# A change to a kernel

A Trainium2 kernel in Tile for eight cores. Each change is traced through the code before it is run; then its result is given, and at the end why.

## The inputs

From the reference program:

~~~python
D_MODEL = 1024
BATCH = 1
SEQ = 1024
DEPTH = 1
D_MIX = D_MODEL
CONV_WIDTH = D_MIX // 2
CONV_K = 3
ATTN_HEADS = 8
HEAD_DIM = 64
ATTN_WIDTH = ATTN_HEADS * HEAD_DIM
IDX_HEADS = 8
IDX_DIM = 64
TOPK_MAX = 256
Q_BLOCK = 128
GROUP_DIM = 64
N_GROUPS = D_MIX // GROUP_DIM
NORM_EPS = 1e-6
NEG_INF = -1e30
IN_SPLIT_SIZES = (CONV_WIDTH, CONV_WIDTH, CONV_WIDTH, CONV_WIDTH,
                  ATTN_WIDTH, ATTN_WIDTH, ATTN_WIDTH, ATTN_WIDTH,
                  IDX_HEADS * IDX_DIM, IDX_DIM, IDX_HEADS)
IN_COLS = sum(IN_SPLIT_SIZES)
kernel_name = "hybrid_shortconv_dsa_alibi_adaln"
_drawn_inputs = setup_float32
def setup_float32(seed: int = 0) -> dict:
    key = jax.random.key(0)
    ks = jax.random.split(key, 12)
    f32 = jnp.float32
    x = jax.random.normal(ks[0], (BATCH, SEQ, D_MODEL), f32)
    c = jax.random.normal(ks[1], (BATCH, D_MODEL), f32)
    w_ada = jax.random.normal(ks[2], (DEPTH, D_MODEL, 3 * D_MODEL), f32) * (0.5 * D_MODEL ** -0.5)
    b_ada = jax.random.normal(ks[3], (DEPTH, 3 * D_MODEL), f32) * 0.02
    w_in = jax.random.normal(ks[4], (DEPTH, D_MODEL, IN_COLS), f32) * (D_MODEL ** -0.5)
    conv_w = jax.random.normal(ks[5], (DEPTH, CONV_K, CONV_WIDTH), f32) * (CONV_K ** -0.5)
    conv_b = jax.random.normal(ks[6], (DEPTH, CONV_WIDTH), f32) * 0.02
    idx_k_gain = 1.0 + 0.02 * jax.random.normal(ks[7], (DEPTH, IDX_DIM), f32)
    idx_k_bias = 0.02 * jax.random.normal(ks[8], (DEPTH, IDX_DIM), f32)
    mix_norm_gain = 1.0 + 0.02 * jax.random.normal(ks[9], (DEPTH, D_MIX), f32)
    w_out = jax.random.normal(ks[10], (DEPTH, D_MIX, D_MODEL), f32) * (D_MIX ** -0.5)
    final_gain = 1.0 + 0.02 * jax.random.normal(ks[11], (D_MODEL,), f32)
    return {"x": x, "c": c, "w_ada": w_ada, "b_ada": b_ada, "w_in": w_in,
            "conv_w": conv_w, "conv_b": conv_b, "idx_k_gain": idx_k_gain,
            "idx_k_bias": idx_k_bias, "mix_norm_gain": mix_norm_gain,
            "w_out": w_out, "final_gain": final_gain}
def setup_float32(seed=0):
    import zlib
    import numpy as np
    out = dict(_drawn_inputs(seed))
    spreads = {}
    factors = {'conv_b': 8.0,
     'idx_k_gain': 4.777,
     'idx_k_bias': 5.523,
     'mix_norm_gain': 8.0,
     'final_gain': 2.824}
    for name, (base, spread) in spreads.items():
        noise = np.random.default_rng([zlib.crc32(name.encode()), seed]).standard_normal(out[name].shape)
        drawn = base * np.exp(spread * noise) if base else spread * noise
        out[name] = __import__('jax').numpy.asarray(drawn.astype(out[name].dtype))
    for name, factor in factors.items():
        out[name] = (out[name] * factor).astype(out[name].dtype)
    return out
def setup_inputs():
    return {k: jnp.asarray(v).astype(jnp.bfloat16) for k, v in setup_float32(0).items()}
~~~

## The kernel

This version passes the check below.

~~~python
from contextlib import ExitStack
import numpy as np
from statistics import NormalDist
import ml_dtypes
from concourse import bass, mybir
from concourse.replica_groups import get_cc_xor_peer_info
A = mybir.AluOpType
F = mybir.ActivationFunctionType
BF = mybir.dt.bfloat16
F32 = mybir.dt.float32
X = mybir.AxisListType.X
SH = ("core_a", "core_b", "hbm")
NB = ml_dtypes.bfloat16
WIN = 24
K = 256
TG = K - WIN / 2 - 0.5
SECANT_AT = (1, 3, 4)
STEPS = [0.9, 0.6, 0.9, 0.5, 0.5]
SLOW, FAST = 0.3, 2.0
NIT = len(STEPS) + 1
def input_shard_spec():
    return {
        "w_ada": (None, None, SH),
        "b_ada": (None, SH),
        "conv_w": (None, None, SH),
        "conv_b": (None, SH),
        "w_out": (None, SH, None),
        "mix_norm_gain": (None, SH),
    }
def _consts():
    i = np.arange(128)
    j, t = i // 16, i % 16
    mats = [np.eye(128, dtype=np.float32)]
    for d in (1, 2):
        same = np.zeros((128, 128), np.float32)
        prev = np.zeros((128, 128), np.float32)
        wrap = np.zeros((128, 128), np.float32)
        for p in range(128):
            if t[p] >= d:
                same[p - d, p] = 1
            else:
                tt = t[p] - d + 16
                prev[16 * j[p] + tt, p] = 1
                if j[p] > 0:
                    wrap[16 * (j[p] - 1) + tt, p] = 1
        mats += [same, prev, wrap]
    mats = np.stack(mats, 1).astype(NB)
    slopes = np.array([2.0 ** -(h + 1) for h in range(8)])
    s = np.arange(1024)
    kaug = np.zeros((4, 8, 1024), np.float32)
    kaug[0] = slopes[:, None] * (s // 8 * 8)
    kaug[1] = slopes[:, None] * (s % 8)
    kaug[2:] = 1.0
    caus = np.zeros((8, 128, 1024), np.float32)
    qaug = np.zeros((8, 4, 8, 128), np.float32)
    NS = 8 + WIN + 1
    scal = np.zeros((8, 128, NS), np.float32)
    for r in range(8):
        q = 128 * j + 16 * r + t
        tie = -(s + 0x1F00).astype(np.uint16).view(NB).astype(np.float32)
        caus[r] = np.where(s[None] <= q[:, None], tie[None], -1e30)
        caus[r, 0:64, 512:] = 0.0
        qaug[r, 0:2] = 1.0
        qaug[r, 2] = -slopes[:, None] * (q // 8 * 8)
        qaug[r, 3] = -slopes[:, None] * (q % 8)
        for p in range(128):
            n = q[p] + 1.0
            z = NormalDist().inv_cdf(1 - TG / n) if n > TG + 1 else -2.2
            z = min(max(z, -2.2), 2.5)
            act = q[p] >= K
            scal[r, p, 0] = z if act else 0.0
            scal[r, p, 1] = 1.0 / (n * NormalDist().pdf(z))
            scal[r, p, 2] = 0.0 if act else -1e20
            scal[r, p, 3] = min(n, K)
            scal[r, p, 8:] = -999.0
            if act:
                scal[r, p, 9:] = K - np.arange(1, WIN + 1) - TG
            else:
                scal[r, p, 8] = n - TG
    return mats, kaug.astype(NB), caus.astype(NB), qaug.astype(NB), scal
def kernel(tc, ins, outs):
    nc = tc.nc
    G = [list(range(8))]
    V, P, C, PE, SY = nc.vector, nc.gpsimd, nc.scalar, nc.tensor, nc.sync
    mats_n, kaug_n, caus_n, qaug_n, scal_n = _consts()
    NS = scal_n.shape[-1]
    mats_d = nc.inline_tensor(mats_n, name="cmats")
    kaug_d = nc.inline_tensor(kaug_n, name="ckaug")
    caus_d = nc.inline_tensor(caus_n, name="ccaus")
    qaug_d = nc.inline_tensor(qaug_n, name="cqaug")
    scal_d = nc.inline_tensor(scal_n, name="cscal")
    x, c, w_ada, b_ada, w_in = ins["x"], ins["c"], ins["w_ada"], ins["b_ada"], ins["w_in"]
    pid = nc.partition_id()
    def after(ins_, dep, sync=True):
        cls = mybir.DependencyClass.Sync if sync else mybir.DependencyClass.NoSync
        tc.add_manual_dep(ins_.ins, dep.ins.name, mybir.DependencyInfo(cls, mybir.DependencyReason.DATA), reason="order")
    with tc.sbuf_pool(name="sb", bufs=1) as sb, tc.sbuf_pool(name="wk", bufs=6) as wk, \
            tc.psum_pool(name="ps", bufs=6) as psp, tc.psum_pool(name="pp", bufs=2) as ppp, \
            ExitStack() as stack, \
            tc.manual_schedule(engines={mybir.EngineType.DVE, mybir.EngineType.Pool, mybir.EngineType.SP, mybir.EngineType.PE, mybir.EngineType.Activation}):
        T = lambda shape, dt, name, tag=None: sb.tile(shape, dt, name=name, tag=tag or name)
        PS = lambda name, shape=[128, 512], dt=F32: psp.tile(shape, dt, name=name, tag="s")
        PO = lambda name, shape=[128, 512], dt=F32: ppp.tile(shape, dt, name=name, tag="o")
        stg = T([11, 128], BF, "stg")
        SY.dma_start(out=stg[0:8], in_=c[0].rearrange("(k p) -> k p", p=128))
        mats = T([128, 7, 128], BF, "mats")
        SY.dma_start(out=mats[:, 0], in_=mats_d[:, 0])
        SY.dma_start(out=stg[8:11], in_=b_ada[0].rearrange("(k p) -> k p", p=128))
        wada = T([128, 8, 384], BF, "wada")
        wav = w_ada[0].rearrange("(k p) n -> p k n", p=128)
        SY.dma_start(out=wada[:, 0:5], in_=wav[:, 0:5])
        SY.dma_start(out=wada[:, 5:8], in_=wav[:, 5:8])
        xo = T([128, 1024], BF, "xo")
        xv = x[0].rearrange("(j r t) d -> j r t d", j=8, r=8)
        SY.dma_start(out=xo[:], in_=xv[:, bass.ds(pid, 1)])
        widx = T([128, 8, 584], BF, "widx")
        wiv = w_in[0].rearrange("(k p) n -> p k n", p=128)[:, :, 4096:4680]
        SY.dma_start(out=widx[:, :, 512:584], in_=wiv[:, :, 512:584])
        SY.dma_start(out=widx[:, 0:4, 0:512], in_=wiv[:, 0:4, 0:512])
        wtail = SY.dma_start(out=widx[:, 4:8, 0:512], in_=wiv[:, 4:8, 0:512])
        stg2 = T([2, 128], BF, "stg2")
        for n, nm in enumerate(("idx_k_gain", "idx_k_bias")):
            SY.dma_start(out=stg2[n:n + 1].rearrange("o (a b) -> o a b", a=2), in_=ins[nm][0:1, :].unsqueeze(1).broadcast_to([1, 2, 64]))
        scal = T([128, NS], F32, "scal")
        SY.dma_start(out=scal[:], in_=scal_d[bass.ds(pid, 1)].rearrange("o p f -> (o p) f"))
        wcol = T([128, 8, 8, 64], BF, "wcol")
        order = [4, 5, 6, 7, 0, 1, 2, 3]
        wv = w_in[0].rearrange("(k p) n -> p k n", p=128)[:, :, 0:4096].rearrange("p k (g r c) -> p k g r c", g=8, r=8)
        def load_w(n):
            return SY.dma_start(out=wcol[:, :, n], in_=wv[:, :, order[n], bass.ds(pid, 1)].rearrange("p k o c -> p k (o c)"))
        load_w(0), load_w(1)
        wo = T([128, 1024], BF, "wo")
        gcv = T([128, 1], BF, "gcv")
        caus = T([128, 1024], BF, "caus")
        SY.dma_start(out=caus[:], in_=caus_d[bass.ds(pid, 1)].rearrange("o p f -> (o p) f"))
        SY.dma_start(out=wo[:], in_=ins["w_out"][0])
        SY.dma_start(out=gcv[:], in_=ins["mix_norm_gain"][0].unsqueeze(1))
        ident = mats[:, 0]
        wrm = T([128, 512], BF, "wrm")
        P.memset(wrm[:], 0.0)
        ones = T([128, 128], BF, "ones")
        P.memset(ones[:], 1.0)
        nhalf = T([128, 8], F32, "nhalf")
        P.memset(nhalf[:], -0.5)
        phalf = T([128, 1], F32, "phalf")
        P.memset(phalf[:], 0.5)
        S = T([128, 1024], F32, "S")
        P.memset(S[0:64, 512:1024], -1e30)
        vst = T([128, 8, 65], BF, "vst")
        P.memset(vst[:, :, 64:65], 1.0)
        tm = T([128, WIN + 1], F32, "tm")
        P.memset(tm[:, 0:1], -1e29)
        Pt = T([128, 8, 8, 128], BF, "Pt")
        oall = [T([128, 7, 512], BF, f"oall{q}") for q in range(2)]
        for o in oall:
            V.memset(o[:], 0.0)
        md = T([128, 8, 3], F32, "md")
        kia = T([128, 8, 2, 128], BF, "kia")
        halls = [T([128, 8, 4, 128], BF, f"hall{q}") for q in range(2)]
        kall = T([68, 8, 1024], BF, "kall")
        qall = T([68, 8, 128], BF, "qall")
        vall = T([128, 8, 8, 65], BF, "vall")
        yrc = T([128, 8, 64], BF, "yrc")
        yra = T([64, 8, 128], BF, "yra")
        wout = T([128, 8, 1024], BF, "wout")
        cc = stack.enter_context(tc.collective(replica_groups=G, sems=10, shared_outs=[
            md[:], kia[:], halls[0][:], halls[1][:], kall[:], qall[:], vall[:], yra[:], yrc[:], wout[:]]))
        nsem = iter(cc.sems)
        def gather(dst, src):
            sem = next(nsem)
            inc = cc.remote_dma_broadcast_einops(dst, src, remote_sem=sem, repeat="R p f -> S p R f")
            return lambda: cc.wait_inc(sem, inc, acquire=[dst])
        def alltoall(dst, src):
            sem = next(nsem)
            inc = cc.remote_dma_broadcast_einops(dst, src, remote_sem=sem, rearrange="R p S f -> S p R f")
            return lambda: cc.wait_inc(sem, inc, acquire=[dst])
        def warm(n, rhs, lhs=None):
            d = PS("wrmp")
            for i in range(n):
                PE.matmul(d[:], ones[:] if lhs is None else lhs, rhs, start=True, stop=True)
        for j in range(1, 8):
            P.memset(Pt[:, j, :, 0:16 * j], 0.0)
        warm(4, wrm[:])
        pt = PS("pt", [128, 11], BF)
        PE.transpose(pt[:], stg[:], ident[0:11, 0:11])
        th8 = T([128, 8], F32, "th8")
        C.activation(out=th8[:], in_=pt[:, 0:8], func=F.Tanh, scale=0.5)
        ca32 = T([128, 8], F32, "ca32")
        V.scalar_tensor_tensor(out=ca32[:], in0=th8[:], scalar=1.0, in1=pt[:, 0:8], op0=A.add, op1=A.mult)
        ca = T([128, 8, 2], BF, "ca")
        V.tensor_copy(out=ca[:, :, 0], in_=ca32[:])
        V.tensor_tensor(out=ca[:, :, 1], in0=ca32[:], in1=ca[:, :, 0], op=A.subtract)
        bT = T([128, 3], F32, "bT")
        V.tensor_copy(out=bT[:], in_=pt[:, 8:11])
        idf = T([128, 128], F32, "idf")
        P.tensor_copy(out=idf[:], in_=ident)
        sq = T([128, 1024], BF, "sq")
        st1 = T([128, 8], F32, "st1")
        C.activation(out=sq[:, 0:512], in_=xo[:, 0:512], func=F.Square, accum_out=st1[:, 0:1])
        V.scalar_tensor_tensor(out=sq[:, 512:1024], in0=xo[:, 512:1024], scalar=1.0, in1=xo[:, 512:1024], op0=A.mult, op1=A.mult, accum_out=st1[:, 6:7])
        warm(4, wrm[:], ident)
        pm = PS("pm", [128, 3, 2])
        for g in range(3):
            for k in range(8):
                PE.matmul(pm[:, g], wada[:, k, 128 * g:128 * g + 128], ca[:, k], start=(k == 0), stop=(k == 7))
        mod = T([128, 3], F32, "mod")
        V.scalar_tensor_tensor(out=bT[:], in0=pm[:, :, 0], scalar=0.5, in1=bT[:], op0=A.mult, op1=A.add)
        modi = V.scalar_tensor_tensor(out=mod[:], in0=pm[:, :, 1], scalar=0.5, in1=bT[:], op0=A.mult, op1=A.add)
        after(wtail, modi)
        gather(md[:], mod[:])()
        mdv = md[:].rearrange("p a b -> p (a b)")
        warm(9, xo[:, 0:512])
        def rstd_of(dst, src, inv_n, w, E=V):
            E.tensor_scalar(out=dst, in0=src, scalar1=inv_n, scalar2=1e-6, op0=A.mult, op1=A.add)
            P.tensor_tensor(out=dst, in0=dst, in1=nhalf[:, 0:w], op=A.pow)
        V.tensor_tensor(out=st1[:, 0:1], in0=st1[:, 0:1], in1=st1[:, 6:7], op=A.add)
        rstd_of(st1[:, 1:2], st1[:, 0:1], 1.0 / 1024, 1)
        rd = T([128, 2, 128], BF, "rd")
        V.tensor_scalar(out=rd[:, 0], in0=ident, scalar1=st1[:, 1:2], scalar2=None, op0=A.mult)
        V.scalar_tensor_tensor(out=rd[:, 1], in0=ident, scalar=st1[:, 1:2], in1=rd[:, 0], op0=A.mult, op1=A.subtract)
        sc1 = T([128, 8], F32, "sc1")
        hhi = T([128, 8, 128], BF, "hhi")
        hlo = T([128, 8, 128], BF, "hlo")
        h32 = T([128, 8, 128], F32, "h32")
        pxs = []
        for kk in range(2):
            for nm in ("pxA", "pxV"):
                px = PS(nm, [128, 4, 128])
                pxs.append(px)
                for k in range(4):
                    for u in range(2):
                        PE.matmul(px[:, k], xo[:, 512 * kk + 128 * k:512 * kk + 128 * k + 128], rd[:, u], start=(u == 0), stop=(u == 1))
        V.tensor_scalar(out=sc1[:], in0=mdv[:, 8:16], scalar1=1.0, scalar2=None, op0=A.add)
        for k in range(8):
            pxA, pxV = pxs[2 * (k // 4)], pxs[2 * (k // 4) + 1]
            C.activation(out=hhi[:, k], in_=pxA[:, k % 4], func=F.Identity, scale=sc1[:, k:k + 1], bias=mdv[:, k:k + 1])
            V.tensor_scalar(out=h32[:, k], in0=pxV[:, k % 4], scalar1=sc1[:, k:k + 1], scalar2=mdv[:, k:k + 1], op0=A.mult, op1=A.add)
            if k % 2:
                (V if k == 7 else P).tensor_tensor(out=hlo[:, k - 1:k + 1], in0=h32[:, k - 1:k + 1], in1=hhi[:, k - 1:k + 1], op=A.subtract)
            if k == 3:
                hw0 = gather(halls[0][:].rearrange("p r k i -> p r (k i)"), hhi[:, 0:4].rearrange("p k i -> p (k i)"))
        pkw = PS("pkw", [128, 72])
        pqi = PS("pqi")
        for k in range(8):
            PE.matmul(pkw[:], hhi[:, k], widx[:, k, 512:584], start=(k == 0), stop=False)
            PE.matmul(pqi[:], hhi[:, k], widx[:, k, 0:512], start=(k == 0), stop=False)
        pt2 = PS("pt2", [128, 2], BF)
        PE.transpose(pt2[:], stg2[:], ident[0:2, 0:2])
        stT = T([128, 2], F32, "stT")
        C.copy(out=stT[:], in_=pt2[:])
        for k in range(8):
            PE.matmul(pkw[:], hlo[:, k], widx[:, k, 512:584], start=False, stop=(k == 7))
        for k in range(8):
            PE.matmul(pqi[:], hlo[:, k], widx[:, k, 0:512], start=False, stop=(k == 7))
        bn = T([128, 6], F32, "bn")
        mvv = T([128, 4], F32, "mvv")
        V.bn_stats(out=bn[:], in_=pkw[:, 0:64])
        V.bn_aggr(out=mvv[:, 0:2], in_=bn[:])
        rstd_of(mvv[:, 2:3], mvv[:, 1:2], 1.0, 1)
        wsg = T([128, 8], F32, "wsg")
        wab = T([128, 8], F32, "wab")
        V.tensor_scalar(out=wsg[:], in0=pkw[:, 64:72], scalar1=0.0, scalar2=2.0, op0=A.is_ge, op1=A.mult)
        V.tensor_scalar(out=wsg[:], in0=wsg[:], scalar1=-1.0, scalar2=None, op0=A.add)
        V.tensor_tensor(out=wab[:], in0=pkw[:, 64:72], in1=wsg[:], op=A.mult)
        kn = T([128, 2, 64], F32, "kn")
        V.tensor_scalar(out=kn[:], in0=pkw[:, 0:64].unsqueeze(1).broadcast_to([128, 2, 64]), scalar1=mvv[:, 0:1], scalar2=mvv[:, 2:3], op0=A.subtract, op1=A.mult)
        pkA = PS("pkA")
        pkV = PS("pkV")
        hown = lambda k: halls[k // 4][:, :, k % 4]
        pqk = [PO("pqk", [128, 4, 128]) for _ in range(2)]
        qkq = [(half, k) for kk in range(2) for half in range(2) for k in range(4 * kk, 4 * kk + 4)]
        def qk_some(n):
            for half, k in qkq[:n]:
                PE.matmul(pqk[half][:], wcol[:, k, 0:2].rearrange("p a b -> p (a b)"), hown(k)[:, 4 * half:4 * half + 4], start=(k == 0), stop=(k == 7))
            del qkq[:n]
        for pk in (pkA, pkV):
            PE.transpose(pk[:, 0:128], kn[:].rearrange("p a b -> p (a b)"), idf[:])
        hw0()
        qk_some(8)
        kim = T([128, 2, 128], BF, "kim")
        k32 = T([128, 128], F32, "k32")
        C.activation(out=kim[:, 0], in_=pkA[:, 0:128], func=F.Identity, scale=stT[:, 0:1], bias=stT[:, 1:2])
        V.tensor_scalar(out=k32[:], in0=pkV[:, 0:128], scalar1=stT[:, 0:1], scalar2=stT[:, 1:2], op0=A.mult, op1=A.add)
        kimi = V.tensor_tensor(out=kim[:, 1], in0=k32[:], in1=kim[:, 0], op=A.subtract)
        kw_ = gather(kia[:].rearrange("p r u i -> p r (u i)"), kim[:].rearrange("p u i -> p (u i)"))
        hw1 = gather(halls[1][:].rearrange("p r k i -> p r (k i)"), hhi[:, 4:8].rearrange("p k i -> p (k i)"))
        kw_()
        hw1()
        lw = load_w(2)
        after(lw, kimi)
        for n in (3, 5, 6, 4, 7):
            load_w(n)
        SY.dma_start(out=mats[:, 1:7], in_=mats_d[:, 1:7])
        cw = T([128, 4, 64], BF, "cw")
        SY.dma_start(out=cw[:, 0:3].rearrange("p a b -> p (a b)"), in_=ins["conv_w"][:].rearrange("o k c -> o (k c)").broadcast_to([128, 192]))
        fg = T([128, 1024], BF, "fg")
        SY.dma_start(out=fg[:], in_=ins["final_gain"][:].unsqueeze(0).broadcast_to([128, 1024]))
        SY.dma_start(out=cw[:, 3], in_=ins["conv_b"][0:1, :].broadcast_to([128, 64]))
        SY.dma_start(out=kall[64:68], in_=kaug_d[:])
        SY.dma_start(out=qall[64:68], in_=qaug_d[bass.ds(pid, 1)].rearrange("o a h i -> (o a) h i"))
        wsp = T([128, 4], F32, "wsp")
        wap = T([128, 4], F32, "wap")
        qi = T([128, 8, 2, 64], BF, "qi")
        pq3 = pqi[:].rearrange("p (h d) -> p h d", h=8)
        C.copy(out=qi[:, :, 0], in_=pq3)
        v42 = lambda ap: ap.rearrange("p (a b) -> p a b", b=2)
        V.tensor_tensor(out=qi[:, :, 1], in0=pq3, in1=qi[:, :, 0], op=A.subtract)
        for dst, src in ((wsp, wsg), (wap, wab)):
            P.tensor_copy(out=dst[64:128], in_=v42(src[64:128])[:, :, 0])
            P.tensor_copy(out=dst[0:64], in_=v42(src[64:128])[:, :, 1])
        gh = T([128, 8], BF, "gh")
        gl = T([128, 8], BF, "gl")
        P.tensor_copy(out=gh[:], in_=mdv[:, 16:24])
        P.tensor_tensor(out=gl[:], in0=mdv[:, 16:24], in1=gh[:], op=A.subtract)
        gd = T([128, 2, 8, 128], BF, "gd")
        for n, g_ in enumerate((gh, gl)):
            P.tensor_tensor(out=gd[:, n], in0=ident.unsqueeze(1).broadcast_to([128, 8, 128]), in1=g_[:].unsqueeze(2).broadcast_to([128, 8, 128]), op=A.mult)
        gcf = T([128, 1], F32, "gcf")
        P.tensor_copy(out=gcf[:], in_=gcv[:])
        gate = T([128, 1024], F32, "gate", "wada")
        wg = T([128, 1024], BF, "wg")
        def fold(half):
            hs = slice(512 * half, 512 * half + 512)
            pg = PS("pg")
            for n in range(2):
                PE.matmul(pg[:], ones[:], gd[:, n, 4 * half:4 * half + 4], start=(n == 0), stop=(n == 1))
            C.activation(out=gate[:, hs], in_=pg[:], func=F.Identity, scale=gcf[:, 0:1])
            P.tensor_tensor(out=wg[:, hs], in0=gate[:, hs], in1=wo[:, hs], op=A.mult)
        pqT = PS("pqT", [128, 8, 128], BF)
        for h in range(8):
            PE.transpose(pqT[:, h], qi[:, h].rearrange("p a b -> p (a b)"), ident)
        qiT = T([128, 8, 128], BF, "qiT")
        qiP = T([128, 4, 2, 64], BF, "qiP")
        V.tensor_copy(out=qiT[:], in_=pqT[:])
        pqT4 = pqT[:].rearrange("p (a b) i -> p a b i", b=2)
        C.copy(out=qiP[:, :, 0], in_=pqT4[:, :, 1, 64:128])
        C.copy(out=qiP[:, :, 1], in_=pqT4[:, :, 0, 64:128])
        Pk = T([128, 512], F32, "Pk")
        acc = T([128, 8], F32, "acc")
        V.memset(acc[:], 0.0)
        kiv = kia[:].rearrange("p r u (j t) -> p u j r t", t=16)
        slo, spk = [caus[:, 0:512]], [caus[:, 512:1024]]
        kT = T([64, 1024], BF, "kT")
        qT = T([64, 8, 128], BF, "qT")
        kTv = kT[:].rearrange("p (j r t) -> p r j t", j=8, r=8)
        def score(q, k4, w, acc_=None):
            ps = PS("ps")
            for u in range(2):
                PE.matmul(ps[:], q, kiv[:, u, k4:k4 + 4], start=(u == 0), stop=(u == 1))
            R = wk.tile([128, 512], F32, name="R")
            C.activation(out=R[:], in_=ps[:], func=F.Relu, scale=w, accum_out=acc_)
            return R
        def add(R, w, dst, src):
            V.scalar_tensor_tensor(out=dst, in0=R[:], scalar=w, in1=src, op0=A.mult, op1=A.add)
        lower = lambda h: score(qiT[:, h], 0, wab[:, h:h + 1], acc[:, h:h + 1])
        packed = lambda p: score(qiP[:, p].rearrange("p a b -> p (a b)"), 4, wap[:, p:p + 1])
        Sl, Su = S[:, 0:512], S[64:128, 512:1024]
        addl = lambda h, R: add(R, wsg[:, h:h + 1], Sl, Sl if h else caus[:, 0:512])
        addp = lambda p, R: add(R, wsp[:, p:p + 1], Pk[:], Pk[:] if p else caus[:, 512:1024])
        sst = T([128, 8], F32, "sst")
        j8 = T([128, 8], F32, "j8")
        XU = T([128, 512], F32, "XU", "h32")
        Sb = T([128, 1024], BF, "Sb")
        t0, zsd, inv, sd2 = sst[:, 0:1], sst[:, 1:2], sst[:, 2:3], sst[:, 3:4]
        for h in range(6):
            addl(h, lower(h))
        R6 = lower(6)
        R7 = lower(7)
        qk_some(2)
        addp(0, packed(0))
        V.scalar_tensor_tensor(out=j8[:], in0=acc[:], scalar=1.0, in1=acc[:], op0=A.mult, op1=A.mult, accum_out=sd2)
        V.scalar_tensor_tensor(out=j8[:], in0=acc[:], scalar=-1.0 / 512, in1=wsg[:], op0=A.mult, op1=A.mult, accum_out=t0)
        V.tensor_scalar(out=sd2, in0=sd2, scalar1=2.141 / 512 ** 2, scalar2=1e-30, op0=A.mult, op1=A.max)
        P.tensor_tensor(out=sd2, in0=sd2, in1=phalf[:], op=A.pow)
        qk_some(2)
        addp(1, packed(1))
        qk_some(2)
        addp(2, packed(2))
        V.tensor_tensor(out=zsd, in0=sd2, in1=scal[:, 0:1], op=A.mult)
        V.scalar_tensor_tensor(out=inv, in0=sd2, scalar=STEPS[0], in1=scal[:, 1:2], op0=A.mult, op1=A.mult)
        qk_some(2)
        addp(3, packed(3))
        C.copy(out=XU[64:128], in_=Pk[0:64])
        V.tensor_tensor(out=t0, in0=t0, in1=zsd, op=A.subtract)
        addl(6, R6)
        V.tensor_tensor(out=Su, in0=Pk[64:128], in1=XU[64:128], op=A.add)
        C.activation(out=Sb[:, 512:1024], in_=S[:, 512:1024], func=F.Identity, bias=t0)
        addl(7, R7)
        V.tensor_scalar(out=Sb[:, 0:512], in0=Sl, scalar1=t0, scalar2=None, op0=A.add)
        tk = T([128, 16], F32, "tk")
        c_ = lambda i: tk[:, i:i + 1]
        t = scal[:, 2:3]
        e, ep, cl, a_, b_, m_ = c_(0), c_(1), c_(2), c_(3), c_(4), c_(5)
        jb = T([128, 1024], BF, "jb")
        for it in range(NIT):
            ec = (e, ep)[it % 2]
            eo = (ep, e)[it % 2]
            V.tensor_scalar(out=jb[:], in0=Sb[:], scalar1=t, scalar2=-TG, op0=A.is_ge, op1=A.add, accum_out=ec)
            if it == NIT - 1:
                break
            m = STEPS[it]
            if it in SECANT_AT:
                V.tensor_scalar(out=a_, in0=ec, scalar1=b_, scalar2=1 - 1 / FAST, op0=A.mult, op1=A.min)
                V.tensor_scalar(out=a_, in0=a_, scalar1=1 - 1 / SLOW, scalar2=-1.0, op0=A.max, op1=A.add)
                V.reciprocal(out=a_, in_=a_)
                V.scalar_tensor_tensor(out=inv, in0=inv, scalar=-m, in1=a_, op0=A.mult, op1=A.mult)
            V.scalar_tensor_tensor(out=c_(7), in0=ec, scalar=inv, in1=t, op0=A.mult, op1=A.add)
            t = c_(7)
            if it + 1 in SECANT_AT:
                V.reciprocal(out=b_, in_=ec)
        tmp = T([128, 1024], F32, "tmp", "widx")
        V.scalar_tensor_tensor(out=tmp[:], in0=jb[:], scalar=-2e30, in1=S[:], op0=A.mult, op1=A.add)
        for w in range(0, WIN, 8):
            V.max(out=tm[:, 1 + w:9 + w], in_=tmp[:])
            if w + 8 < WIN:
                V.match_replace(out=tmp[:], in_to_replace=tm[:, 1 + w:9 + w], in_values=tmp[:], imm_value=-2e30)
        dth = c_(8)
        jt = T([128, WIN + 1], F32, "jt")
        V.scalar_tensor_tensor(out=jt[:], in0=scal[:, 8:NS], scalar=ec, in1=tm[:], op0=A.is_equal, op1=A.mult, accum_out=dth)
        mb = T([128, 1024], BF, "mb")
        for half in range(2):
            V.tensor_scalar(out=mb[:, 512 * half:512 * half + 512], in0=S[:, 512 * half:512 * half + 512], scalar1=dth, scalar2=None, op0=A.is_ge)
        for half in range(2):
            fold(half)
        for half in range(2):
            C.copy(out=kTv[:, 4 * half:4 * half + 4], in_=pqk[half][64:128].rearrange("p r (j t) -> p r j t", t=16))
        gather(kall[0:64], kT[:])()
        for half in range(2):
            C.mul(out=qT[:, 4 * half:4 * half + 4], in_=pqk[half][0:64], mul=0.125)
        alltoall(qall[0:64], qT[:])()
        vT = T([64, 1024], BF, "vT")
        saz = T([64, 8, 128], BF, "saz")
        nat = lambda ap, half: ap.rearrange("p r (j t) -> p j r t", t=16)[:, 4 * half:4 * half + 4]
        for half in range(2):
            pvz = PS("pvz")
            for k in range(8):
                hn = halls[k // 4][:].rearrange("p r k (j t) -> p k j r t", t=16)[:, k % 4, 4 * half:4 * half + 4]
                PE.matmul(pvz[:], wcol[:, k, 2:4].rearrange("p a b -> p (a b)"), hn, start=(k == 0), stop=(k == 7))
            C.copy(out=vT[:, 512 * half:512 * half + 512], in_=pvz[0:64])
            zin = pvz[64:128].rearrange("p (j r t) -> p j r t", r=8, t=16)
            C.activation(out=nat(saz[:], half), in_=zin, func=F.Silu)
        alltoall(yra[:], saz[:])()
        prj = T([128, 8, 4, 64], BF, "prj", "kia")
        def project(r):
            pp = PS("pp", [128, 256])
            for k in range(8):
                PE.matmul(pp[:], hown(k)[:, r], wcol[:, k, 4:8].rearrange("p a b -> p (a b)"), start=(k == 0), stop=(k == 7))
            C.copy(out=prj[:, r].rearrange("p a b -> p (a b)"), in_=pp[:])
        u = T([128, 8, 64], BF, "u")
        uw = T([128, 3, 8, 64], BF, "uw")
        szc = T([128, 8, 64], BF, "szc")
        bch = lambda ap: ap.unsqueeze(1).broadcast_to([128, 2, 64])
        def conv_in(q):
            rr = slice(2 * q, 2 * q + 2)
            C.activation(out=szc[:, rr], in_=prj[:, rr, 3], func=F.Silu)
            P.tensor_tensor(out=u[:, rr], in0=prj[:, rr, 1], in1=prj[:, rr, 2], op=A.mult)
            for n in range(3):
                P.tensor_tensor(out=uw[:, n, rr], in0=u[:, rr], in1=bch(cw[:, n]), op=A.mult)
        def logits(j):
            w = 128 - 16 * j
            for b in range(2):
                lg = PS("lg")
                for h in range(4):
                    PE.matmul(lg[:, h * w:h * w + w], kall[:, 4 * b + h, 128 * j:128 * j + 128], qall[:, 4 * b + h, 16 * j:128], start=True, stop=True)
                C.activation(out=Pt[:, j, 4 * b:4 * b + 4, 16 * j:128], in_=lg[:, 0:4 * w].rearrange("p (h w) -> p h w", h=4), func=F.Exp)
        project(0)
        pv = PS("pv", [128, 8, 64], BF)
        for j in range(8):
            PE.transpose(pv[:, j], vT[:, 128 * j:128 * j + 128], ident[0:64, 0:64])
        C.copy(out=vst[:, :, 0:64], in_=pv[:])
        gather(vall[:].rearrange("p h j d -> p h (j d)"), vst[:].rearrange("p j d -> p (j d)"))()
        gather(wout[:], wg[:])()
        for r in range(1, 8):
            project(r)
            if r % 2:
                conv_in(r // 2)
        for j in range(5):
            logits(j)
        pc = PS("pc", [128, 8, 64])
        PE.matmul(pc[:], ident, uw[:, 2], start=True, stop=False)
        PE.matmul(pc[:], ident, cw[:, 3].unsqueeze(1).broadcast_to([128, 8, 64]), start=False, stop=False)
        for dlt in (1, 2):
            b0 = 1 + 3 * (dlt - 1)
            PE.matmul(pc[:], mats[:, b0], uw[:, 2 - dlt], start=False, stop=False)
            PE.matmul(pc[:, 1:8], mats[:, b0 + 1], uw[:, 2 - dlt, 0:7], start=False, stop=False)
            PE.matmul(pc[:, 0:1], mats[:, b0 + 2], uw[:, 2 - dlt, 7:8], start=False, stop=(dlt == 2))
        for j in range(5, 8):
            logits(j)
        mT = T([128, 8, 128], BF, "mT")
        for half in range(2):
            pmT = PS("pmT", [128, 4, 128], BF)
            for j in range(4):
                PE.transpose(pmT[:, j], mb[:, 512 * half + 128 * j:512 * half + 128 * j + 128], ident)
            if half == 0:
                C.copy(out=mT[:, 0:4], in_=pmT[:])
            else:
                V.tensor_copy(out=mT[:, 4:8], in_=pmT[:])
        pcs = T([128, 8, 64], F32, "pcs", "Pk")
        C.copy(out=pcs[:], in_=pc[:])
        lnj = T([128, 1], F32, "lnj")
        C.activation(out=lnj[:], in_=phalf[:], func=F.Sqrt)
        epsb = T([128, 1], F32, "epsb")
        P.memset(epsb[:], 1e-6)
        yc = T([128, 8, 64], F32, "yc")
        yq = T([128, 8, 64], F32, "yq", "caus")
        gs = T([128, 8], F32, "gs")
        P.tensor_tensor(out=yc[:], in0=pcs[:], in1=prj[:, :, 0], op=A.mult)
        for g in range(8):
            C.activation(out=yq[:, g], in_=yc[:, g], func=F.Square, accum_out=gs[:, g:g + 1])
        C.activation(out=gs[:], in_=gs[:], func=F.Sqrt, scale=1.0 / 64, bias=epsb[:])
        ys = T([128, 8, 64], F32, "ys", "tmp2")
        P.tensor_tensor(out=ys[:], in0=yc[:], in1=szc[:], op=A.mult)
        pcnt = PS("pcnt", [128, 32])
        for j in range(8):
            PE.matmul(pcnt[:, 0:1], mT[:, j], ones[:, 0:1], start=(j == 0), stop=(j == 7))
        chk = T([128, 17], BF, "chk")
        po = [PO("po", [128, 4, 65]) for _ in range(2)]
        for b in range(2):
            PE.matmul(po[b][:].rearrange("p a b -> p (a b)"), ones[:], wrm[:, 0:260], start=True, stop=False)
        o2 = T([128, 8, 64], F32, "o2")
        sm = T([128, 8], F32, "sm")
        go = T([128, 8], F32, "go")
        y2 = T([128, 8, 64], BF, "y2")
        for j in range(8):
            V.tensor_tensor(out=Pt[:, j, :, 16 * j:128], in0=Pt[:, j, :, 16 * j:128], in1=mT[:, j, 16 * j:128].unsqueeze(1).broadcast_to([128, 8, 128 - 16 * j]), op=A.mult)
            for h in range(8):
                PE.matmul(po[h // 4][:, h % 4], Pt[:, j, h], vall[:, h, j], start=False, stop=(j == 7 and h % 4 == 3))
            if j == 4:
                V.reciprocal(out=gs[:], in_=gs[:])
                P.tensor_tensor(out=szc[:], in0=ys[:], in1=gs[:].unsqueeze(2).broadcast_to([128, 8, 64]), op=A.mult)
                alltoall(yrc[:], szc[:])()
                stack.close()
                c2 = stack.enter_context(tc.collective(replica_groups=G, sems=2, shared_outs=[o[:] for o in oall]))
        C.activation(out=o2[:, 0:4], in_=po[0][:, :, 0:64], func=F.Square)
        C.activation(out=o2[:, 4:8], in_=po[1][:, :, 0:64], func=F.Square)
        for b in range(2):
            V.tensor_copy(out=sm[:, 4 * b:4 * b + 4], in_=po[b][:, :, 64])
        P.tensor_scalar(out=chk[:, 0:8], in0=sm[:], scalar1=1e-15, scalar2=None, op0=A.is_ge)
        sm2 = T([128, 8], F32, "sm2")
        V.scalar_tensor_tensor(out=sm2[:], in0=sm[:], scalar=64e-6, in1=sm[:], op0=A.mult, op1=A.mult)
        V.tensor_reduce(out=go[:], in_=o2[:], axis=X, op=A.add)
        V.tensor_tensor(out=go[:], in0=go[:], in1=sm2[:], op=A.add)
        P.tensor_scalar(out=chk[:, 8:16], in0=go[:], scalar1=1e37, scalar2=None, op0=A.is_le)
        gr = T([128, 8], F32, "gr")
        C.activation(out=gr[:], in_=go[:], func=F.Sqrt, scale=1.0 / 64)
        V.reciprocal(out=gr[:], in_=gr[:])
        yT = T([128, 8, 128], BF, "yT")
        def new_pw():
            pw = [PS("pw") for _ in range(2)]
            for half in range(2):
                PE.matmul(pw[half][:], ident, xo[:, 512 * half:512 * half + 512], start=True, stop=False)
            return pw
        def proj(pw, ks, half):
            for k in ks:
                PE.matmul(pw[half][:], yT[:, k], wout[:, k, 512 * half:512 * half + 512], start=False, stop=(k == ks[-1]))
        def attn_t(b, y2):
            pya = PS("pya", [128, 2, 128], BF)
            for k in range(2):
                PE.transpose(pya[:, k], y2[:, 4 * b + 2 * k:4 * b + 2 * k + 2].rearrange("p a b -> p (a b)"), ident)
            return pya
        def attn_gate(b, pya):
            yv = yra[:, 4 * b:4 * b + 4].rearrange("p (k u) i -> p u k i", u=2)
            for uu in range(2):
                V.tensor_tensor(out=yT[64 * uu:64 * uu + 64, 4 + 2 * b:6 + 2 * b], in0=pya[64 * uu:64 * uu + 64], in1=yv[:, uu], op=A.mult)
        om = [T([128, 512], BF, f"om{q}") for q in range(2)]
        def finish(pw):
            for half in range(2):
                C.activation(out=sq[:, 512 * half:512 * half + 512], in_=pw[half][:], func=F.Square, accum_out=st1[:, 2 + half:3 + half])
                if half == 0:
                    V.tensor_scalar(out=st1[:, 4:5], in0=st1[:, 2:3], scalar1=1.0 / 1024, scalar2=1e-6, op0=A.mult, op1=A.add)
            C.activation(out=st1[:, 5:6], in_=st1[:, 3:4], func=F.Sqrt, scale=1.0 / 1024, bias=st1[:, 4:5])
            V.reciprocal(out=st1[:, 5:6], in_=st1[:, 5:6])
            for q in range(2):
                V.scalar_tensor_tensor(out=om[q][:], in0=pw[q][:], scalar=st1[:, 5:6], in1=fg[:, 512 * q:512 * q + 512], op0=A.mult, op1=A.mult)
        pw = new_pw()
        pyas = []
        for b in range(2):
            V.tensor_tensor(out=y2[:, 4 * b:4 * b + 4], in0=po[b][:, :, 0:64], in1=gr[:, 4 * b:4 * b + 4].unsqueeze(2).broadcast_to([128, 4, 64]), op=A.mult)
            pyas.append(attn_t(b, y2))
        pyc = PS("pyc", [128, 4, 128], BF)
        for k in range(4):
            PE.transpose(pyc[:, k], yrc[:, 2 * k:2 * k + 2].rearrange("p a b -> p (a b)"), ident)
        C.copy(out=yT[:, 0:4], in_=pyc[:])
        for b in range(2):
            attn_gate(b, pyas[b])
        V.tensor_tensor(out=chk[:, 16:17], in0=pcnt[:, 0:1], in1=scal[:, 3:4], op=A.is_equal)
        pck = PS("pck", [128, 17])
        PE.matmul(pck[:], ones[:], chk[:], start=True, stop=True)
        for half in range(2):
            proj(pw, (4, 5, 6, 7, 0, 1, 2, 3), half)
        bad = T([128, 17], F32, "bad")
        nbad = T([128, 1], F32, "nbad")
        V.tensor_scalar(out=bad[:], in0=pck[:], scalar1=127.5, scalar2=0.0, op0=A.is_lt, op1=A.add, accum_out=nbad[:])
        flag = T([1, 1], mybir.dt.int32, "flag")
        V.tensor_copy(out=flag[:], in_=nbad[0:1])
        finish(pw)
        redo = nc.values_load(flag[:], engines=[mybir.EngineType.DVE, mybir.EngineType.Activation, mybir.EngineType.PE], min_val=0, max_val=17)
        def slow():
            W = T([128, 2, 1024], F32, "W", "hall0")
            D = T([128, 2, 1024], F32, "D", "hall1")
            m8 = T([128, 8], F32, "m8")
            V.tensor_copy(out=W[:, 0], in_=S[:])
            for _ in range(K // 8):
                V.max(out=m8[:], in_=W[:, 0])
                V.match_replace(out=W[:, 0], in_to_replace=m8[:], in_values=W[:, 0], imm_value=-3e38)
            V.tensor_scalar(out=W[:, 0], in0=W[:, 0], scalar1=-2e38, scalar2=None, op0=A.is_lt)
            V.scalar_tensor_tensor(out=W[:, 0], in0=S[:], scalar=-1e29, in1=W[:, 0], op0=A.is_gt, op1=A.mult)
            V.tensor_scalar(out=W[:, 0], in0=W[:, 0], scalar1=-1.0, scalar2=1e30, op0=A.add, op1=A.mult)
            mxx = T([128, 8], F32, "mxx")
            ssum = T([128, 8], F32, "ssum")
            po2 = PS("po2", [128, 8, 64])
            Ptv = Pt[:].rearrange("p a b c -> p (a b c)")
            for h in range(8):
                L = (W[:, 1], D[:, h % 2])[h % 3 != 0]
                for half in range(2):
                    pl = PS("pl")
                    hs = slice(512 * half, 512 * half + 512)
                    PE.matmul(pl[:], qall[:, h], kall[:, h, hs], start=True, stop=True)
                    V.tensor_tensor(out=L[:, hs], in0=pl[:], in1=W[:, 0, hs], op=A.add)
                V.tensor_reduce(out=mxx[:, h:h + 1], in_=L, axis=X, op=A.max)
                V.tensor_scalar(out=mxx[:, h:h + 1], in0=mxx[:, h:h + 1], scalar1=-1.0, scalar2=None, op0=A.mult)
                o_ = 2048 * (h % 4)
                Pm, PTt = Ptv[:, o_:o_ + 1024], Ptv[:, o_ + 1024:o_ + 2048]
                C.activation(out=Pm, in_=L, func=F.Exp, bias=mxx[:, h:h + 1], accum_out=ssum[:, h:h + 1])
                pT = PS("pT", [128, 8, 128], BF)
                for j in range(8):
                    PE.transpose(pT[:, j], Pm[:, 128 * j:128 * j + 128], ident)
                C.copy(out=PTt, in_=pT[:].rearrange("p a b -> p (a b)"))
                for j in range(8):
                    PE.matmul(po2[:, h], PTt[:, 128 * j:128 * j + 128], vall[:, h, j, 0:64], start=(j == 0), stop=(j == 7))
            V.reciprocal(out=ssum[:], in_=ssum[:])
            V.tensor_tensor(out=o2[:], in0=po2[:], in1=ssum[:].unsqueeze(2).broadcast_to([128, 8, 64]), op=A.mult)
            V.tensor_tensor(out=yc[:], in0=o2[:], in1=o2[:], op=A.mult)
            V.tensor_reduce(out=go[:], in_=yc[:], axis=X, op=A.add)
            C.activation(out=gr[:], in_=go[:], func=F.Sqrt, scale=1.0 / 64, bias=epsb[:])
            V.reciprocal(out=gr[:], in_=gr[:])
            V.tensor_tensor(out=y2[:], in0=o2[:], in1=gr[:].unsqueeze(2).broadcast_to([128, 8, 64]), op=A.mult)
            for b in range(2):
                attn_gate(b, attn_t(b, y2))
            pw2 = new_pw()
            for half in range(2):
                proj(pw2, range(8), half)
            finish(pw2)
        with tc.If(redo != 0):
            slow()
        for arm in tc.SwitchCoreId([mybir.EngineType.Pool]):
            rank = arm.logical % 8
            base = arm.logical - rank
            if rank:
                peer = get_cc_xor_peer_info(arm.logical, rank, node_id_4=arm.node_id_4)
                for q in range(2):
                    c2.remote_dma(oall[q][:, rank - 1], om[q][:], remote_sem=c2.sems[q], pid=peer.peer_pid,
                                  routing_id=peer.peer_routing_id, dma_engine_mask=peer.peer_dma_mask)
            else:
                total = sum(bin(get_cc_xor_peer_info(base + r, r, node_id_4=arm.node_id_4).peer_dma_mask).count("1") for r in range(1, 8))
                c2.wait_entry_barrier(synchronizes=[o[:] for o in oall])
                for q in range(2):
                    c2.wait_inc(c2.sems[q], total, acquire=[oall[q][:]])
        stack.close()
        ov = outs[0][0].rearrange("(j r t) d -> j t r d", j=8, r=8)
        for q in range(2):
            SY.dma_start(out=ov[:, :, 0, 512 * q:512 * q + 512], in_=om[q][:])
        for q in range(2):
            for j in range(8):
                SY.dma_start(out=ov[j][:, 1:8, 512 * q:512 * q + 512], in_=oall[q][16 * j:16 * j + 16])
~~~

## The check

Each version is built for the chip and then run in the instruction-level simulator with its race detector on. The run must end, and the outputs must be finite and agree with the reference within bounds. A version can fail by a data race, a semaphore race, a deadlock, NaN or inf, wrong values, a read of memory that it has not written, or a refusal by the build. The simulator fills memory that was never written with NaN and refuses most reads of bytes that still belong to an earlier tile. Tile gives a tile its slot at its first write; tiles of one tag take their slots in the order in which the code first writes them, while other ready work may be reordered; a deadlock over slots is found when the kernel is built.

## Change 1, to the kernel above

~~~diff
--- before.py
+++ after.py
@@ -14,9 +14,9 @@
 WIN = 24
 K = 256
 TG = K - WIN / 2 - 0.5
-SECANT_AT = (1, 3, 4)
-STEPS = [0.9, 0.6, 0.9, 0.5, 0.5]
-SLOW, FAST = 0.3, 2.0
+SECANT_AT = (1, 2, 3)
+STEPS = [0.8, 0.9, 0.7, 0.6, 0.7]
+SLOW, FAST = 0.2, 2.0
 NIT = len(STEPS) + 1
 def input_shard_spec():
     return {
@@ -72,6 +72,7 @@
             scal[r, p, 1] = 1.0 / (n * NormalDist().pdf(z))
             scal[r, p, 2] = 0.0 if act else -1e20
             scal[r, p, 3] = min(n, K)
+            scal[r, p, 4] = 5.142 / 512 ** 2 * (z * z - 1) / 6 if act else 0.0
             scal[r, p, 8:] = -999.0
             if act:
                 scal[r, p, 9:] = K - np.arange(1, WIN + 1) - TG
@@ -362,31 +363,41 @@
         XU = T([128, 512], F32, "XU", "h32")
         Sb = T([128, 1024], BF, "Sb")
         t0, zsd, inv, sd2 = sst[:, 0:1], sst[:, 1:2], sst[:, 2:3], sst[:, 3:4]
-        for h in range(6):
-            addl(h, lower(h))
-        R6 = lower(6)
-        R7 = lower(7)
-        qk_some(2)
-        addp(0, packed(0))
+        Rl, Rp = [], []
+        for p in range(4):
+            Rl.append(lower(p))
+            addl(p, Rl[p])
+            Rp.append(packed(p))
+            addp(p, Rp[p])
+        for h in range(4, 8):
+            Rl.append(lower(h))
+        qk_some(8)
+        C.copy(out=XU[64:128], in_=Pk[0:64])
+        addl(4, Rl[4])
+        addl(5, Rl[5])
+        V.tensor_tensor(out=Su, in0=Pk[64:128], in1=XU[64:128], op=A.add)
+        k3, rv = sst[:, 4:5], sst[:, 5:6]
+        j9 = T([128, 8], F32, "j9")
         V.scalar_tensor_tensor(out=j8[:], in0=acc[:], scalar=1.0, in1=acc[:], op0=A.mult, op1=A.mult, accum_out=sd2)
-        V.scalar_tensor_tensor(out=j8[:], in0=acc[:], scalar=-1.0 / 512, in1=wsg[:], op0=A.mult, op1=A.mult, accum_out=t0)
+        V.scalar_tensor_tensor(out=j9[:], in0=acc[:], scalar=-1.0 / 512, in1=wsg[:], op0=A.mult, op1=A.mult, accum_out=t0)
         V.tensor_scalar(out=sd2, in0=sd2, scalar1=2.141 / 512 ** 2, scalar2=1e-30, op0=A.mult, op1=A.max)
-        P.tensor_tensor(out=sd2, in0=sd2, in1=phalf[:], op=A.pow)
-        qk_some(2)
-        addp(1, packed(1))
-        qk_some(2)
-        addp(2, packed(2))
-        V.tensor_tensor(out=zsd, in0=sd2, in1=scal[:, 0:1], op=A.mult)
-        V.scalar_tensor_tensor(out=inv, in0=sd2, scalar=STEPS[0], in1=scal[:, 1:2], op0=A.mult, op1=A.mult)
-        qk_some(2)
-        addp(3, packed(3))
-        C.copy(out=XU[64:128], in_=Pk[0:64])
+        P.tensor_tensor(out=zsd, in0=sd2, in1=phalf[:], op=A.pow)
+        V.scalar_tensor_tensor(out=j8[:], in0=j8[:], scalar=1.0, in1=j9[:], op0=A.mult, op1=A.mult, accum_out=k3)
+        V.reciprocal(out=rv, in_=sd2)
+        V.tensor_tensor(out=k3, in0=k3, in1=rv, op=A.mult)
+        addl(6, Rl[6])
+        V.scalar_tensor_tensor(out=t0, in0=k3, scalar=scal[:, 4:5], in1=t0, op0=A.mult, op1=A.add)
+        V.scalar_tensor_tensor(out=inv, in0=zsd, scalar=STEPS[0], in1=scal[:, 1:2], op0=A.mult, op1=A.mult)
+        V.tensor_tensor(out=zsd, in0=zsd, in1=scal[:, 0:1], op=A.mult)
         V.tensor_tensor(out=t0, in0=t0, in1=zsd, op=A.subtract)
-        addl(6, R6)
-        V.tensor_tensor(out=Su, in0=Pk[64:128], in1=XU[64:128], op=A.add)
+        addl(7, Rl[7])
+        V.tensor_scalar(out=Sb[:, 0:512], in0=Sl, scalar1=t0, scalar2=None, op0=A.add)
+        for half in range(2):
+            C.copy(out=kTv[:, 4 * half:4 * half + 4], in_=pqk[half][64:128].rearrange("p r (j t) -> p r j t", t=16))
+        gather(kall[0:64], kT[:])()
+        for half in range(2):
+            fold(half)
         C.activation(out=Sb[:, 512:1024], in_=S[:, 512:1024], func=F.Identity, bias=t0)
-        addl(7, R7)
-        V.tensor_scalar(out=Sb[:, 0:512], in0=Sl, scalar1=t0, scalar2=None, op0=A.add)
         tk = T([128, 16], F32, "tk")
         c_ = lambda i: tk[:, i:i + 1]
         t = scal[:, 2:3]
@@ -421,15 +432,11 @@
         for half in range(2):
             V.tensor_scalar(out=mb[:, 512 * half:512 * half + 512], in0=S[:, 512 * half:512 * half + 512], scalar1=dth, scalar2=None, op0=A.is_ge)
         for half in range(2):
-            fold(half)
-        for half in range(2):
-            C.copy(out=kTv[:, 4 * half:4 * half + 4], in_=pqk[half][64:128].rearrange("p r (j t) -> p r j t", t=16))
-        gather(kall[0:64], kT[:])()
-        for half in range(2):
             C.mul(out=qT[:, 4 * half:4 * half + 4], in_=pqk[half][0:64], mul=0.125)
         alltoall(qall[0:64], qT[:])()
         vT = T([64, 1024], BF, "vT")
         saz = T([64, 8, 128], BF, "saz")
+        pvzs = []
         nat = lambda ap, half: ap.rearrange("p r (j t) -> p j r t", t=16)[:, 4 * half:4 * half + 4]
         for half in range(2):
             pvz = PS("pvz")
@@ -437,7 +444,9 @@
                 hn = halls[k // 4][:].rearrange("p r k (j t) -> p k j r t", t=16)[:, k % 4, 4 * half:4 * half + 4]
                 PE.matmul(pvz[:], wcol[:, k, 2:4].rearrange("p a b -> p (a b)"), hn, start=(k == 0), stop=(k == 7))
             C.copy(out=vT[:, 512 * half:512 * half + 512], in_=pvz[0:64])
-            zin = pvz[64:128].rearrange("p (j r t) -> p j r t", r=8, t=16)
+            pvzs.append(pvz)
+        for half in range(2):
+            zin = pvzs[half][64:128].rearrange("p (j r t) -> p j r t", r=8, t=16)
             C.activation(out=nat(saz[:], half), in_=zin, func=F.Silu)
         alltoall(yra[:], saz[:])()
         prj = T([128, 8, 4, 64], BF, "prj", "kia")
@@ -464,17 +473,19 @@
                     PE.matmul(lg[:, h * w:h * w + w], kall[:, 4 * b + h, 128 * j:128 * j + 128], qall[:, 4 * b + h, 16 * j:128], start=True, stop=True)
                 C.activation(out=Pt[:, j, 4 * b:4 * b + 4, 16 * j:128], in_=lg[:, 0:4 * w].rearrange("p (h w) -> p h w", h=4), func=F.Exp)
         project(0)
+        project(1)
         pv = PS("pv", [128, 8, 64], BF)
         for j in range(8):
             PE.transpose(pv[:, j], vT[:, 128 * j:128 * j + 128], ident[0:64, 0:64])
         C.copy(out=vst[:, :, 0:64], in_=pv[:])
         gather(vall[:].rearrange("p h j d -> p h (j d)"), vst[:].rearrange("p j d -> p (j d)"))()
         gather(wout[:], wg[:])()
-        for r in range(1, 8):
+        conv_in(0)
+        for r in range(2, 8):
             project(r)
             if r % 2:
                 conv_in(r // 2)
-        for j in range(5):
+        for j in range(8):
             logits(j)
         pc = PS("pc", [128, 8, 64])
         PE.matmul(pc[:], ident, uw[:, 2], start=True, stop=False)
@@ -484,8 +495,6 @@
             PE.matmul(pc[:], mats[:, b0], uw[:, 2 - dlt], start=False, stop=False)
             PE.matmul(pc[:, 1:8], mats[:, b0 + 1], uw[:, 2 - dlt, 0:7], start=False, stop=False)
             PE.matmul(pc[:, 0:1], mats[:, b0 + 2], uw[:, 2 - dlt, 7:8], start=False, stop=(dlt == 2))
-        for j in range(5, 8):
-            logits(j)
         mT = T([128, 8, 128], BF, "mT")
         for half in range(2):
             pmT = PS("pmT", [128, 4, 128], BF)
@@ -535,24 +544,24 @@
         C.activation(out=o2[:, 4:8], in_=po[1][:, :, 0:64], func=F.Square)
         for b in range(2):
             V.tensor_copy(out=sm[:, 4 * b:4 * b + 4], in_=po[b][:, :, 64])
-        P.tensor_scalar(out=chk[:, 0:8], in0=sm[:], scalar1=1e-15, scalar2=None, op0=A.is_ge)
+        V.tensor_scalar(out=chk[:, 0:8], in0=sm[:], scalar1=1e-15, scalar2=None, op0=A.is_ge)
+        V.tensor_tensor(out=chk[:, 16:17], in0=pcnt[:, 0:1], in1=scal[:, 3:4], op=A.is_equal)
         sm2 = T([128, 8], F32, "sm2")
         V.scalar_tensor_tensor(out=sm2[:], in0=sm[:], scalar=64e-6, in1=sm[:], op0=A.mult, op1=A.mult)
         V.tensor_reduce(out=go[:], in_=o2[:], axis=X, op=A.add)
         V.tensor_tensor(out=go[:], in0=go[:], in1=sm2[:], op=A.add)
-        P.tensor_scalar(out=chk[:, 8:16], in0=go[:], scalar1=1e37, scalar2=None, op0=A.is_le)
         gr = T([128, 8], F32, "gr")
         C.activation(out=gr[:], in_=go[:], func=F.Sqrt, scale=1.0 / 64)
         V.reciprocal(out=gr[:], in_=gr[:])
         yT = T([128, 8, 128], BF, "yT")
         def new_pw():
-            pw = [PS("pw") for _ in range(2)]
+            pw = [PO("pw") for _ in range(2)]
             for half in range(2):
                 PE.matmul(pw[half][:], ident, xo[:, 512 * half:512 * half + 512], start=True, stop=False)
             return pw
-        def proj(pw, ks, half):
+        def proj(pw, ks, half, last):
             for k in ks:
-                PE.matmul(pw[half][:], yT[:, k], wout[:, k, 512 * half:512 * half + 512], start=False, stop=(k == ks[-1]))
+                PE.matmul(pw[half][:], yT[:, k], wout[:, k, 512 * half:512 * half + 512], start=False, stop=(last and k == ks[-1]))
         def attn_t(b, y2):
             pya = PS("pya", [128, 2, 128], BF)
             for k in range(2):
@@ -572,29 +581,29 @@
             V.reciprocal(out=st1[:, 5:6], in_=st1[:, 5:6])
             for q in range(2):
                 V.scalar_tensor_tensor(out=om[q][:], in0=pw[q][:], scalar=st1[:, 5:6], in1=fg[:, 512 * q:512 * q + 512], op0=A.mult, op1=A.mult)
-        pw = new_pw()
+        P0 = [mybir.EngineType.DVE, mybir.EngineType.Activation, mybir.EngineType.PE]
+        V.tensor_scalar(out=chk[:, 8:16], in0=go[:], scalar1=1e37, scalar2=None, op0=A.is_le)
+        pck = PS("pck", [128, 17])
+        PE.matmul(pck[:], ones[:], chk[:], start=True, stop=True)
         pyas = []
         for b in range(2):
             V.tensor_tensor(out=y2[:, 4 * b:4 * b + 4], in0=po[b][:, :, 0:64], in1=gr[:, 4 * b:4 * b + 4].unsqueeze(2).broadcast_to([128, 4, 64]), op=A.mult)
             pyas.append(attn_t(b, y2))
+        bad = T([128, 17], F32, "bad")
+        nbad = T([128, 1], F32, "nbad")
+        V.tensor_scalar(out=bad[:], in0=pck[:], scalar1=127.5, scalar2=0.0, op0=A.is_lt, op1=A.add, accum_out=nbad[:])
+        flag = T([1, 1], mybir.dt.int32, "flag")
+        V.tensor_copy(out=flag[:], in_=nbad[0:1])
+        pw = new_pw()
         pyc = PS("pyc", [128, 4, 128], BF)
         for k in range(4):
             PE.transpose(pyc[:, k], yrc[:, 2 * k:2 * k + 2].rearrange("p a b -> p (a b)"), ident)
         C.copy(out=yT[:, 0:4], in_=pyc[:])
         for b in range(2):
             attn_gate(b, pyas[b])
-        V.tensor_tensor(out=chk[:, 16:17], in0=pcnt[:, 0:1], in1=scal[:, 3:4], op=A.is_equal)
-        pck = PS("pck", [128, 17])
-        PE.matmul(pck[:], ones[:], chk[:], start=True, stop=True)
-        for half in range(2):
-            proj(pw, (4, 5, 6, 7, 0, 1, 2, 3), half)
-        bad = T([128, 17], F32, "bad")
-        nbad = T([128, 1], F32, "nbad")
-        V.tensor_scalar(out=bad[:], in0=pck[:], scalar1=127.5, scalar2=0.0, op0=A.is_lt, op1=A.add, accum_out=nbad[:])
-        flag = T([1, 1], mybir.dt.int32, "flag")
-        V.tensor_copy(out=flag[:], in_=nbad[0:1])
-        finish(pw)
-        redo = nc.values_load(flag[:], engines=[mybir.EngineType.DVE, mybir.EngineType.Activation, mybir.EngineType.PE], min_val=0, max_val=17)
+        for half in range(2):
+            proj(pw, (0, 1, 2, 3), half, False)
+        redo = nc.values_load(flag[:], engines=P0, min_val=0, max_val=17)
         def slow():
             W = T([128, 2, 1024], F32, "W", "hall0")
             D = T([128, 2, 1024], F32, "D", "hall1")
@@ -637,12 +646,11 @@
             V.tensor_tensor(out=y2[:], in0=o2[:], in1=gr[:].unsqueeze(2).broadcast_to([128, 8, 64]), op=A.mult)
             for b in range(2):
                 attn_gate(b, attn_t(b, y2))
-            pw2 = new_pw()
-            for half in range(2):
-                proj(pw2, range(8), half)
-            finish(pw2)
         with tc.If(redo != 0):
             slow()
+        for half in range(2):
+            proj(pw, (4, 5, 6, 7), half, True)
+        finish(pw)
         for arm in tc.SwitchCoreId([mybir.EngineType.Pool]):
             rank = arm.logical % 8
             base = arm.logical - rank
~~~

### Trace

1. Hunks in order.
 - Constants: `SECANT_AT`, `STEPS`, `SLOW`; still five steps, six counts.
 - `scal[r, p, 4]`: a formerly unused column of `scal`.
 - Score section: packed and lower heads interleave; new `j9`, `k3`, `rv` in `sst[:, 4:6]`; `zsd` now holds the deviation; the `kall` gather and `fold` move ahead of the search.
 - `pvzs`: the two Silu reads move after both copies.
 - `project(1)`, `conv_in(0)` and `logits(5..7)` move.
 - `chk` columns are written by VectorE; `new_pw` takes tag "o"; `proj` gains `last`.
 - Tail: `pck`, `flag` earlier; `proj` split around the `If`; `finish` once, after it.

2. Constants. Is `b_` written before every use? At it=0, `it + 1 in SECANT_AT` writes it; it=1 uses it and rewrites for 2; it=2 rewrites for 3; it=3 is the last secant; it=4 uses `inv` alone. Is `reciprocal(ec)` ever of zero? TG = 256 - 12 - 0.5 = 243.5, so a count minus TG is a half-integer. The divisor `a_` lies between max(…, 1 - 1/0.2 = -4) - 1 = -5 and 0.5 - 1 = -0.5, never zero. Inactive rows have `t` = -1e20 and equal counts, so `a_` = -0.5 and `inv` grows by 2m, staying finite; `t` does not move at that magnitude.

3. Column 4. `z` and `act` are set above the new line, and `scal[r, p, 8:] = -999.0` starts at 8, so it survives. NS = 33 covers it. `scal` is loaded whole by one DMA.

4. Score loop, R slots. Tag R has six buffers. The write order is l0 p0 l1 p1 l2 p2 l3 p3 l4 l5 l6 l7. Tile 7 (l3) takes l0's slot, read by `addl(0)` long before; l4 (9th) waits on l1; l7 (12th) waits on p2, read by `addp(2)`, which precedes it on VectorE and needs nothing later. The four tiles l4..l7 stay live to their own adds, `addl(4)` to `addl(7)`, under six. No cycle.

5. Operands of the earlier packed scores. `wap`, `wsp` are written by GpSimd and `qiP` by ScalarE before the loop in program order. `addp(0)` reads `caus[:, 512:1024]`, and later ones read `Pk`. `XU` copies `Pk[0:64]` after `addp(3)`; `Su` reads `Pk[64:128]` and `XU[64:128]`, both starting in the same quadrant.

6. Statistics chain. `j8` = acc², `sd2` = max(scaled sum, 1e-30), `zsd` = sd2^0.5 on GpSimd. `j9` = -acc·wsg/512. `k3` = Σ j8·j9 = -Σ acc³·wsg/512, written over `j8` elementwise at identical addresses, with no shift between input and output. `rv` = 1/sd2, finite thanks to the floor. Then `inv` reads `zsd` as the deviation before `zsd` is multiplied by `scal[:, 0:1]`; the order is right. `sd2` has no later reader wanting the root. Does the sign fit? For a rectified Gaussian the third central moment over mean cubed is (0.798 - 0.598 + 0.127)/0.0635 ≈ 5.14, matching 5.142. The threshold is mean + zσ + (z²-1)/6·κ3/σ²; `t0` is its negative, and `k3` is already negative. Consistent.

7. Can a poor starting threshold give wrong values? If `ec` matches no entry of `scal[:, 8:NS]`, `dth` is 0, and if the selected count differs, `chk[:, 16:17]` becomes 0, so the flag selects `slow()`. The values therefore rest on the fallback, traced in step 12.

8. Early `kall` gather. The count of `qk_some` is 8 + 8 = 16, the full list, so both `pqk` halves reach k=7 before the kT copies. Semaphore draws stay md, hw0, kia, hw1, kall, qall, yra, vall, wout, yrc: ten of ten. Could the wait block something the send needs? The send needs only `kT`, made from `pqk`; the pow and all earlier GpSimd work precede it. Every core sends before waiting. Afterwards `fold` needs `gd`, `gcf`, `wo`, all written earlier; `gate` takes tag "wada", whose last reader is the `pm` matmul. `kall[64:68]` is disjoint from the gathered rows.

9. ScalarE's `Sb[:, 512:1024]` now follows two gate activations. `gate` needs `pg` from TensorE, queued after the `qk_some` matmuls; nothing there waits on `Sb`. `Su` and `t0` precede it.

10. `pvz`: two tiles of tag "s" live together, six slots; the reads of partitions 0:64 and 64:128 stay on ScalarE. `project(0)`, `project(1)` fill `prj[:, 0:2]` before `conv_in(0)`; r = 2..7 then calls conv_in(1), (2), (3), so all of `uw` is written before `pc`. `prj` waits for the score reads of `kia`, all earlier. `logits(5..7)` need `kall` and `qall`, and the `Pt` memsets are at the top.

11. Tail, PSUM. Tag "o" has two slots: pqk, then po, then pw. `pw`'s first write comes after the y2 multiplications, the final reads of `po`, and TensorE's preceding work is transposes of that same y2; no wait on anything behind `pw`. Is `po` touched later? `slow` uses `po2` of tag "s". Tag "s" order is pcnt, pck, pya, pya, pyc, with `pcnt` read by the moved VectorE compare before `pck` is issued. All 17 columns of `chk` are written before the `pck` matmul: 0:8, 16, then 8:16. The PSUM compare has one PSUM input, as the Trainium skill's PSUM page requires.

12. The accumulation across the `If`. `new_pw` starts each bank, k = 0..3 add without stop, then 4..7 add with stop at k=7. Could `slow` clear the written bits? By the PSUM page `first_mm` clears only the bank it targets; `po2`, `pl`, `pT`, `pya` use tag "s" slots while `pw` still holds both "o" slots until `finish`. `slow` rewrites `y2` and `yT[:, 4:8]`; the earlier matmuls read only `yT[:, 0:4]`, and the later ones read the updated half. On the skipped arm the first `attn_gate` supplied it. NaN in the first y2 is thus replaced before any use in `pw`.

13. `proj` is called with `last` at both sites, the calls inside `slow` are gone, `P0` names the same three engines. `om` is written once after the `If`, before `remote_dma` reads it. `j9` adds 32 bytes a partition, negligible.

14. Weighing. No fault was found. The riskiest new access is the open `pw` group held across `slow`; it is closed by `pw = [PO("pw") for _ in range(2)]`, which keeps its banks apart from every matmul in the branch. Remaining doubt lies in how the builder handles an open group around the `If` and in numeric tuning, which the fallback covers. The forecast is a pass.

Verdict before the run: it passes the check (chance of passing: 86 in 100).

### Result

The version passed the check.

## Why change 1 passed

A near version deadlocked:

~~~text
concourse.bass_interp.DeadlockException: Deadlock detected!
Tile pl_1123 (needed by I-1048, BassTileConditionalBlock from kernel.py::649) is waiting for a slot of tag 's' of pool 'ps' (bufs=6); only 2 of that tag's slots are held (by pw_1014, pw_1015), but this control-flow block can't start until as many are free as its body uses.
If the tiles on a line above must be live at the same time, raise bufs= for their tag or give some of them another tag.
Core 0, ins I-1356, InstMatmult from kernel.py::564 deadlocked waiting for instruction I-1349, InstTensorTensor from kernel.py::573 to complete in instruction I-1356
[cut]
~~~

From that version to this one:

~~~diff
--- before.py
+++ after.py
@@ -556,5 +556,5 @@
         yT = T([128, 8, 128], BF, "yT")
         def new_pw():
-            pw = [PS("pw") for _ in range(2)]
+            pw = [PO("pw") for _ in range(2)]
             for half in range(2):
                 PE.matmul(pw[half][:], ident, xo[:, 512 * half:512 * half + 512], start=True, stop=False)
~~~

The riskiest spot is the accumulation group `pw`, opened before `with tc.If(redo != 0):` and now read by `finish(pw)` only after it. Both its tiles therefore hold their slots while the conditional block must start.

The deciding rule is the message's: the block "can't start until as many are free as its body uses". By the code, `slow()` creates 27 tiles of tag "s" (`po2`, sixteen `pl`, eight `pT`, two `pya`), more than the six slots `bufs=6` gives. With `PS("pw")`, "only 2 of that tag's slots are held (by pw_1014, pw_1015)", which leaves four. The block waits for `finish(pw)` to release the other two, and `finish(pw)` comes after the block. Counted from the hunk header, the line that begins "Core 0" has the matmul of `proj` (line 564) waiting for the multiplication of `attn_gate` (line 573), likely the one inside the branch that never starts.

`pw = [PO("pw") for _ in range(2)]` puts `pw` on tag "o", which `slow()` never uses; `po`, that tag's earlier holder, is last read by the y2 multiplications. The kernel before the change used `PS("pw")` safely because `finish(pw)` preceded the `If`, and `pw2` lived inside the branch.

The sums themselves were not at stake: under either tag a live PSUM tile has a bank of its own, and by the Trainium skill's PSUM page a `start=True` matmul clears written bits only in the bank it targets.

On a chip. No chip run of this version is shown, and a pass in the simulator leaves that open.

The trace in hindsight. Steps 11 and 12 decided it: they place `pw` on tag "o" and list `po2`, `pl`, `pT`, `pya` as tag "s". The line named in step 14 is the right one, but its reason, banks kept "apart from every matmul in the branch", covers only the sums, which tag "s" would have kept apart as well. Slots were not counted: 27 "s" tiles in `slow()` against six slots, with `pw` released only after the block. Step 14 left "how the builder handles an open group around the `If`" as a doubt; the pass settles it for this build and simulator, and the near version's message shows the slot rule that a tile held across the block must meet. Recounts agree: 16 `qk_some` matmuls, ten semaphores, R slots l0, l1, p2, divisor from -5 to -0.5.

To carry over. When a change keeps a tile live across a conditional block whose body does not use it, count the slots of its tag that the tiles first written in the body use: the block starts only when that many are free, so the tile needs a tag the body leaves alone or slots to spare.
